# A change to a kernel

A Trainium2 kernel in raw Bass. Each change is traced through the code before it is run; then its result is given, and at the end why.

## The inputs

From the reference program:

~~~python
D_MODEL = 1024
BATCH = 1
SEQ = 512
DEPTH = 2
HEAD_DIM = 64
D_FF = 2816
ROPE_THETA = 10000.0
NORM_EPS = 1e-6
NEG_INF = -1e30
A_HEADS = 4
A_VDIM = 2 * HEAD_DIM
A_OUT = A_HEADS * A_VDIM
A_QBLOCK = 128
A_SIZES = (2 * A_HEADS * HEAD_DIM, 2 * A_HEADS * HEAD_DIM, A_OUT)
A_COLS = sum(A_SIZES)
B_HEADS = 8
B_DIM = B_HEADS * HEAD_DIM
B_W_RANK = 64
B_A_RANK = 64
B_G_RANK = 128
B_GN_EPS = 64e-5
B_SIZES = (B_DIM, B_DIM, B_DIM, B_W_RANK, B_A_RANK, B_G_RANK)
B_COLS = sum(B_SIZES)
AB_COLS = A_COLS + B_COLS
C_HEADS = 8
C_KV_GROUPS = 2
C_HPG = C_HEADS // C_KV_GROUPS
C_OUT = C_HEADS * HEAD_DIM
C_KVW = C_KV_GROUPS * HEAD_DIM
CMP_BLOCK = 32
CMP_STRIDE = 16
CMP_HIDDEN = 256
SLC_BLOCK = 64
N_SELECT = 16
WINDOW = 512
C_QBLOCK = 64
FORCE_BONUS = 1e4
C_SIZES = (C_OUT, C_KVW, C_KVW, C_KVW, C_KVW, C_KVW, C_KVW, 3 * C_HEADS)
C_COLS = sum(C_SIZES)
D_HEADS = 4
D_QK = 64
D_V = 128
D_OUT = D_HEADS * D_V
D_CHUNK = 64
D_CONV = 4
D_COLS = sum(D_SIZES)
N_GROUPS = 4
def setup_inputs(seed=0):
    out = dict(first_inputs(seed))
    for name, value in second_inputs(seed + 1).items():
        if name != "x":
            out[name + "_2"] = value
    return out
def setup_inputs(seed=0):
    import zlib
    import numpy as np
    out = dict(_drawn_inputs(seed))
    spreads = {}
    factors = {'rwkv_lnw': 3.95,
     'nsa_pe_k': 25.54,
     'mlstm_conv_b': 26.28,
     'mlstm_ig_b': 64.0,
     'mlstm_norm': 31.576,
     'mla_q_norm_g_2': 3.056,
     'ffb_norm': 3.367,
     'diff_subln': 3.221,
     'rwkv_lnb': 4.556,
     'mlstm_conv_w': 8.0,
     'mlstm_fg_b': 8.0,
     'nsa_pe_v': 3.671}
    for name, (base, spread) in spreads.items():
        noise = np.random.default_rng([zlib.crc32(name.encode()), seed]).standard_normal(out[name].shape)
        drawn = base * np.exp(spread * noise) if base else spread * noise
        out[name] = jnp.asarray(drawn.astype(out[name].dtype))
    for name, factor in factors.items():
        out[name] = (out[name] * factor).astype(out[name].dtype)
    return out
~~~

## The kernel

This version passes the check below. Parts that the changes do not touch are left out, as marked.

~~~python
from contextlib import ExitStack, contextmanager
import numpy as np
import concourse.bass as bass
from concourse import mybir
F32 = mybir.dt.float32
I32 = mybir.dt.int32
F32R = mybir.dt.float32r
ALU = mybir.AluOpType
ACT = mybir.ActivationFunctionType
AX = mybir.AxisListType
P = 128
T = 512
D = 1024
KT = D // P
# ... lines 15 to 18 left out
HEAD = 64
CHUNK = 2048
class Core:
    def __init__(self, nc, ctx):
        self.nc = nc
        self.ctx = ctx
        self.n = 0
        self.streams = []
        self.loads = [0, 0]
    def sb(self, ctx, name, shape, dt=F32):
        self.n += 1
        return ctx.enter_context(self.nc.sbuf_tensor(f"{name}_{self.n}", shape, dt))
# ... lines 31 to 34 left out
        sems = [nc.alloc_semaphore(f"{s}_{name}_{self.n}") for s in signals.split()]
# ... lines 36 to 41 left out
    def link(ins):
        count[0] += 1
        ins.then_inc(sem, 1)
        eng.wait_ge(sem, count[0])
        return ins
# ... lines 47 to 57 left out
    signals = "high_done split_done weights_used"
    def __init__(self, C, ctx, sems, count):
        self.C, self.count = C, count
        self.high_done, self.split_done, self.weights_used = sems
        self.parts = C.sb(ctx, "weights", [P, 2, 2, CHUNK])
        self.before = list(C.loads)
        for u in range(2):
            C.loads[u] += (count - u + 1) // 2
    def load(self, sp, pair, u, src, first=False):
# ... lines 67 to 88 left out
    signals = "squared added"
    def __init__(self, C, sems, src, ready):
        self.C, self.src, self.ready = C, src, ready
        self.squared, self.added = sems
# ... lines 93 to 98 left out
    def pool(self, pool):
        s = self.C.squares
        for m in range(1, KT - 1):
            pool.wait_ge(self.squared, m + 1)
            if m >= 2:
                pool.wait_ge(self.added, m - 1)
            self.C.nc.gpsimd.tensor_tensor(s[:, 0], s[:, 0], s[:, 1 + (m + 1) % 2], ALU.add).then_inc(self.added, 1)
class Rstd:
    signals = "parts_added total_summed ln_done rstd_done"
    def __init__(self, C, ctx, sems, sums=None, bank=6):
        self.C, self.sums, self.bank = C, sums, bank
        self.parts_added, self.total_summed, self.ln_done, self.rstd_done = sems
        self.rstd = C.sb(ctx, "rstd", [P, T])
        self.early = C.sb(ctx, "early", [P, 1])
# ... lines 113 to 125 left out
    def act(self, act):
        self.C.nc.scalar.activation(self.early[:, :], self.C.eps, ACT.Ln)
        act.wait_ge(self.total_summed, 1)
        self.C.nc.scalar.activation(self.rstd[:, :], self.C.ps[:, self.bank], ACT.Ln, bias=self.C.eps, scale=1.0 / D).then_inc(self.ln_done, 1)
        act.wait_ge(self.ln_done, 1)
        self.C.nc.scalar.activation(self.rstd[:, :], self.rstd[:, :], ACT.Exp, scale=-0.5).then_inc(self.rstd_done, 1)
class Activations:
    signals = "raw_done high_done_h h_done"
    def __init__(self, C, ctx, sems):
        self.C = C
        self.raw_done, self.high_done, self.done = sems
        self.hi, self.lo = C.sb(ctx, "act_high", [P, KT, T]), C.sb(ctx, "act_low", [P, KT, T])
# ... lines 138 to 156 left out
        C = self.C
# ... lines 158 to 164 left out
    signals = "updated post_link renormed squared added post_parts_added post_total_summed post_ln_done post_rstd_done squared_x added_x"
    def __init__(self, C, ctx, sems, post, scale):
        self.C, self.post, self.scale = C, post, scale
# ... lines 168 to 184 left out
        add = self.post[0] == "add"
# ... lines 186 to 193 left out
    def act(self, act):
        if self.post:
            self.rstd.act(act)
            for m in range(KT):
                self.last.square(act, m)
# ... lines 199 to 201 left out
    def pool(self, pool):
        self.sums.pool(pool)
        if self.post:
            pool.wait_ge(self.rstd.rstd_done, 1)
            self.last.pool(pool)
# ... lines 207 to 216 left out
def ffn_stage(C, name, norm, io, scale, taps=None, post=None):
    nc, x, ps = C.nc, C.x, C.ps
    gates = io[name + "_gates"]
    downs = [io[f"{name}_down{half}"] for half in range(2)]
    signals = " ".join((WeightChunks.signals, Rstd.signals, Activations.signals, "conv_link conv_done silu_done product_done high_part_done act_done half_updated", Finish.signals))
    with C.stage(name, signals) as (ctx, blk, sems):
        conv_link, conv_done, silu_done, product_done, high_part_done, act_done, half_updated = sems[10:17]
# ... lines 224 to 229 left out
            conv = C.sb(ctx, "conv", [P, 2, T])
# ... lines 231 to 234 left out
        block = ctx.enter_context(blk)
# ... lines 236 to 364 left out
        def _(pool):
            finish.pool(pool)
# ... lines 367 to 376 left out
def proj_stage(C, name, norm, flat, plan, beside=()):
    nc, x, ps = C.nc, C.x, C.ps
# ... lines 379 to 386 left out
        summed, copied, beside_loaded = sems[10:]
# ... lines 388 to 390 left out
        block = ctx.enter_context(blk)
# ... lines 392 to 432 left out
        def _(dve):
            rstd.dve(dve)
            chunks.low(dve, 0, 0, views[0].shape[1])
            h.dve_norm(dve, norm, rstd)
            for n in range(1, len(plan)):
                chunks.low(dve, n // 2, n % 2, views[n].shape[1])
# ... lines 439 to 444 left out
def out_stage(C, name, w, mixed, post=False):
    nc, ps = C.nc, C.ps
# ... lines 447 to 449 left out
            post = ("add", post, C.sb(ctx, "y", [P, KT, T]))
# ... lines 451 to 453 left out
        block = ctx.enter_context(blk)
        @block.sync
        def _(sp):
            for n in range(2, KT // 2):
                chunks.load(sp, n // 2, n % 2, w[n])
            chunks.load_next(sp)
# ... lines 460 to 495 left out
        def _(pool):
            finish.pool(pool)
# ... lines 498 to 515 left out
    cos, sin = np.ones((P, T), np.float32), np.zeros((P, T), np.float32)
    for r in range(first, P if first == 0 else first + dim):
        a = ang[(r - first) % (dim // 2)]
        cos[r], sin[r] = np.cos(a), np.sin(a)
# ... lines 520 to 546 left out
    C.ps = C.ctx.enter_context(nc.psum_tensor("ps", [P, 8, T], F32))
    C.x = C.sb(C.ctx, "x", [P, KT, T])
    C.consts = C.sb(C.ctx, "consts", list(consts.shape))
    C.squares = C.sb(C.ctx, "squares", [P, 3, T])
    C.raw = C.sb(C.ctx, "raw", [P, 2, CHUNK])
    C.raw_loaded = [nc.alloc_semaphore(f"raw_loaded_{u}") for u in range(2)]
# ... lines 553 to 555 left out
    C.const = C.table = const
    C.ones, C.ident, C.eps = const("ones"), const("ident"), const("eps")
    a = CONSTS["upper"][0]
    C.mask_pair = C.consts[:, a:a + 2 * P]
    C.late = nc.alloc_semaphore("tables_loaded")
    C.late_count = 16
# ... lines 562 to 566 left out
        block = ctx.enter_context(blk)
# ... lines 568 to 578 left out
        def _(act):
            for m in range(KT):
                act.wait_ge(x_loaded[m // 2], 16)
                act.sem_inc(x_ready, 1)
                sums.square(act, m)
        @block.gpsimd
        def _(pool):
            sums.pool(pool)
def store(C, out, src):
    with C.stage("store", "stored") as (ctx, blk, (stored,)):
        block = ctx.enter_context(blk)
        @block.sync
        def _(sp):
            sp.dma_start(out, src[:]).then_inc(stored, 16)
            sp.wait_ge(stored, 16)
Core.setup = setup
Core.store = store
# ... lines 596 to 602 stand in the diff
        @block.tensor
        def _(pe):
            for n, (tile, rot, cos, sin, scale) in enumerate(items):
                rows = tile.shape[0]
                if n >= BANKS:
                    pe.wait_ge(products_done, n - BANKS + 1)
                nc.tensor.matmul(ps[0:rows, n % BANKS], rot[0:rows, 0:rows], tile, start=True, stop=True).then_inc(rotated, 1)
        @block.vector
        def _(dve):
            link = chain(dve, rope_link)
            for n, (tile, rot, cos, sin, scale) in enumerate(items):
# ... lines 614 to 623 stand in the diff
    LAG_T, LAG_V = 2, 3
    units, joins = [], []
    for g, (sums, rows, dest, ob) in enumerate(groups):
        for i in range(NCH):
            for s, (maps, values) in enumerate(sums):
# ... lines 629 to 636 stand in the diff
        denom = C.sb(ctx, "denom", [P, len(units)])
        block = ctx.enter_context(blk)
# ... lines 639 to 641 left out
        def _(pe):
            def scores(u):
                q, k, mask, keys, coef, m, j = units[u]
                if u >= len(S_BANKS):
                    pe.wait_ge(exp_done, u - len(S_BANKS) + 1)
                nc.tensor.matmul(ps[:, bank(u), 0:keys], q, k, start=True, stop=True).then_inc(scores_done, 1)
# ... lines 648 to 680 left out
        def _(dve):
# ... lines 682 to 689 left out
            def probability(u):
# ... lines 691 to 693 left out
                dve.wait_ge(exp_done, u + 1)
# ... lines 695 to 697 left out
                if m == 0:
                    ins = nc.vector.tensor_scalar(p, p, d, None, ALU.mult)
                else:
                    ins = nc.vector.scalar_tensor_tensor(p, p, d, probs[:, (u - 1) % P_RING, 0:keys], ALU.mult, ALU.add)
                if joins[j][4] == u + 1:
                    ins.then_inc(prob_done, 1)
                else:
                    link(ins)
            def copy(j):
                g, i, s, n_sums, end, keys, values = joins[j]
                w = min(P, keys)
                width = (keys + P - 1) // P * P
                dve.wait_ge(transposed, j + 1)
                if j >= T_RING:
                    dve.wait_ge(values_done, j - T_RING + 1)
                nc.vector.tensor_copy(probs_t[0:w, j % T_RING, 0:width], ps[0:w, T_BANKS[j % len(T_BANKS)], 0:width]).then_inc(copied, 1)
            sent = 0
            for u in range(len(units) + 8):
                if u < len(units):
                    largest(u)
                if 1 <= u <= len(units):
                    probability(u - 1)
                while sent < len(joins) and joins[sent][4] <= u - 1:
                    copy(sent)
                    sent += 1
        @block.scalar
        def _(act):
            def exponent(u):
                q, k, mask, keys, coef, m, j = units[u]
                act.wait_ge(max_done, u + 1)
                if j >= 2:
                    done = max([n + 1 for n, x in enumerate(joins) if x[4] <= u - P_RING + 1] + [0])
                    if done:
                        act.wait_ge(transposed, done)
                nc.scalar.activation(probs[:, u % P_RING, 0:keys], ps[:, bank(u), 0:keys], ACT.Exp, bias=negmax[:, u:u + 1],
                                     accum_out=denom[:, u:u + 1]).then_inc(exp_done, 1)
            copied_banks = 0
            ends = [n + 1 for n, x in enumerate(joins) if x[1] == NCH - 1 and x[2] == x[3] - 1 and groups[x[0]][2] is not None]
            for u in range(len(units) + 12):
                if u < len(units):
                    exponent(u)
                while copied_banks < len(ends) and (joins[ends[copied_banks] - 1][4] <= u - 5 or u >= len(units)):
                    g = joins[ends[copied_banks] - 1][0]
                    act.wait_ge(values_done, ends[copied_banks])
# ... lines 742 to 747 stand in the diff
    with C.stage(name, "squared summed logged rstd_done scaled") as (ctx, blk, (squared, summed, logged, rstd_done, scaled)):
        sq = C.sb(ctx, "sq", [P, n, T])
        block = ctx.enter_context(blk)
        @block.scalar
        def _(act):
            for m in range(n):
                nc.scalar.activation(sq[:, m], src[:, m], ACT.Square).then_inc(squared, 1)
            for m in range(n):
                act.wait_ge(summed, m + 1)
                nc.scalar.activation(sq[:, m], ps[:, m], ACT.Ln, bias=eps, scale=1.0 / count).then_inc(logged, 1)
# ... lines 758 to 761 left out
        def _(pe):
            for m in range(n):
                pe.wait_ge(squared, m + 1)
                nc.tensor.matmul(ps[:, m], mat, sq[:, m], start=True, stop=True).then_inc(summed, 1)
# ... lines 766 to 782 left out
        block = ctx.enter_context(blk)
# ... lines 784 to 793 left out
        def _(act):
            act.wait_ge(multiplied, 1)
            nc.scalar.activation(s[:, :], s[:, :], ACT.Exp).then_inc(exped, 1)
# ... lines 797 to 799 left out
    cos, sin, rot = C.const("cos"), C.const("sin"), C.const("rot")
    items = [(qt[:, n], rot, cos, sin, HEAD ** -0.5) for n in range(4)] + [(kt[:, n], rot, cos, sin, 1.0) for n in range(4)]
    rope_stage(C, "diff_rope", items)
    groups = []
# ... lines 804 to 806 left out
        groups.append(([(maps, lambda j, hd=hd: v[:, j, hd * P:(hd + 1) * P])], slice(0, P), mixed[:, hd], hd))
    attention_stage(C, "diff_attn", groups)
    head_norm_stage(C, "diff_norm", mixed[:, 0:4], mixed[:, 0:4], C.ones, P, C.eps, subln, None, 0.8)
LEVELS = 7
# ... lines 811 to 813 left out
    def __init__(self, C, heads, sems, xt, x, y, masked):
        self.C, self.H, self.G = C, heads, heads // 4
        (self.level_masked, self.y_summed, self.y_copied, self.x_summed, self.xt_summed, self.x_updated,
         self.xt_updated, self.start_turned) = sems
        self.xts, self.x, self.y, self.masked = xt, x, y, masked
# ... lines 819 to 825 left out
    def pool(self, eng, c, mt, ready, ready_value):
        eng.wait_ge(ready, ready_value)
        for n in range(1, LEVELS):
            done = (c * (LEVELS - 1) + n - 2) * self.G
            if done > 0:
                eng.wait_ge(self.y_summed, done)
            self.C.nc.gpsimd.tensor_tensor(self.masked[:, n % 2], mt, self.level(n), ALU.mult).then_inc(self.level_masked, 1)
# ... lines 833 to 838 left out
        L = LEVELS - 1
# ... lines 840 to 867 left out
    def act(self, act, c):
        for n in range(LEVELS - 1):
            for g in range(self.G):
                unit = (c * (LEVELS - 1) + n) * self.G + g
                act.wait_ge(self.y_summed, unit + 1)
                self.C.nc.scalar.activation(self.y[:, 4 * g:4 * g + 4], self.bank(0, g), ACT.Copy).then_inc(self.y_copied, 1)
    def dve(self, dve, c):
        nc = self.C.nc
        L = LEVELS - 1
# ... lines 877 to 888 left out
def rwkv(C, ctx, pt, vec, w2, a2, g2, mixed):
    nc, ps = C.nc, C.ps
# ... lines 891 to 909 left out
        block = sctx.enter_context(blk)
# ... lines 911 to 1002 left out
        block = sctx.enter_context(blk)
        jobs = [(src, dst, c) for src, dst in ((v_t, vrow), (k_t, krow), (a, prow)) for c in range(NCH)]
        @block.tensor
        def _(pe):
            for n, (src, dst, c) in enumerate(jobs):
                if n >= 4:
                    pe.wait_ge(turn_copied, n - 3)
                for m in range(4):
                    mm = nc.tensor.transpose(ps[:, 4 + n % 4, m * P:(m + 1) * P], src[:, m, c * P:(c + 1) * P], C.ident)
                mm.then_inc(turned, 1)
        @block.scalar
        def _(act):
            for n, (src, dst, c) in enumerate(jobs):
                act.wait_ge(turned, n + 1)
                nc.scalar.activation(dst[:, c], ps[:, 4 + n % 4], ACT.Copy).then_inc(turn_copied, 1)
        @block.vector
        def _(dve):
            dve.wait_ge(turned, NCH)
            nc.vector.tensor_tensor(v_t, ps[:, 0:4], v_t, ALU.mult).then_inc(v_link, 1)
    y_t = mixed[:, 4:8]
    H = 8
    with C.stage("rwkv_scan", inverse_signals() + " mats_summed mats_ready mats_link rhs_summed rhs_copied u_summed u_copied y_done y_out state_summed state_link state_ready") as (sctx, blk, sems):
        inv_sems, (mats_summed, mats_ready, mats_link, rhs_summed, rhs_copied, u_summed, u_copied, y_done, y_out, state_summed, state_link, state_ready) = sems[:8], sems[8:]
# ... lines 1026 to 1032 left out
        block = sctx.enter_context(blk)
        RHS, U, Y, S = (6, 7), 2, 0, 1
# ... lines 1035 to 1100 left out
        def _(pool):
            for c in range(NCH):
                inv.pool(pool, c, at[:, :, 3], mats_ready, (c + 1) * H)
        @block.scalar
        def _(act):
            for c in range(NCH):
                inv.act(act, c)
                act.wait_ge(rhs_summed, c + 1)
                nc.scalar.activation(rhs[:, :, :, :], ps[:, 6:8, 0:H // 2 * HEAD].rearrange("p a (h v) -> p a h v", v=HEAD), ACT.Copy).then_inc(rhs_copied, 1)
                act.wait_ge(y_done, c + 1)
                nc.scalar.activation(y_t[:, :, c * P:(c + 1) * P], ps[:, Y].rearrange("p (m i) -> p m i", m=4), ACT.Copy).then_inc(y_out, 1)
    with C.stage("rwkv_norm", "mean_summed centred squared var_summed logged rstd_done norm_link") as (sctx, blk, sems):
        mean_summed, centred, squared, var_summed, logged, rstd_done, norm_link = sems
        block = sctx.enter_context(blk)
        @block.tensor
        def _(pe):
            for m in range(4):
                nc.tensor.matmul(ps[:, m], C.const("pairs"), y_t[:, m], start=True, stop=True).then_inc(mean_summed, 1)
            for m in range(4):
                pe.wait_ge(squared, m + 1)
                nc.tensor.matmul(ps[:, 4 + m], C.const("pairs"), e[:, m], start=True, stop=True).then_inc(var_summed, 1)
# ... lines 1122 to 1133 left out
        def _(act):
# ... lines 1135 to 1137 left out
            for m in range(4):
                act.wait_ge(var_summed, m + 1)
                nc.scalar.activation(e[:, m], ps[:, 4 + m], ACT.Ln, bias=C.const("gn_eps"), scale=1.0 / HEAD).then_inc(logged, 1)
# ... lines 1141 to 1174 stand in the diff
    v_cmp = C.sb(ctx, "v_cmp", [P, 2 * HEAD])
    with C.stage("compress", "w1_loaded_k w1_loaded_v w2_loaded stacked_k stacked_v hidden_summed hidden_done cmp_summed cmp_copied gates_done gate_link rotated rope_link") as (sctx, blk, sems):
        w1_loaded_k, w1_loaded_v, w2_loaded, stacked_k, stacked_v, hidden_summed, hidden_done, cmp_summed, cmp_copied, gates_done, gate_link, rotated, rope_link = sems
# ... lines 1178 to 1182 left out
        block = sctx.enter_context(blk)
        @block.sync
        def _(sp):
            for n, loaded in enumerate((w1_loaded_k, w1_loaded_v)):
                sp.dma_start(w1[:, n], weights[n][0].rearrange("(a p) f -> p a f", p=P)).then_inc(loaded, 16)
                sp.dma_start(w2[:, n], weights[n][1].rearrange("(a p) f -> p a f", p=P)).then_inc(w2_loaded, 16)
# ... lines 1189 to 1202 left out
            nc.vector.tensor_tensor(turn[:, 0], k_cmp[:, :], C.table("cos")[:, at], ALU.mult)
            link(nc.vector.tensor_tensor(turn[:, 1], ps[:, 5, 0:N_CMP], C.table("sin")[:, at], ALU.mult))
# ... lines 1205 to 1224 left out
            nc.tensor.matmul(ps[:, 5, 0:N_CMP], C.const("rot"), k_cmp[:, :], start=True, stop=True).then_inc(rotated, 1)
# ... lines 1226 to 1240 left out
    cos, sin, rot = C.table("cos"), C.table("sin"), C.const("rot")
    rope_stage(C, "nsa_rope", [(qt[:, m], rot, cos, sin, HEAD ** -0.5) for m in range(4)] + [(z, rot, cos, sin, 1.0) for z in (ks, kw)])
    groups = []
    for hd in range(8):
        g, m = hd // 4, hd % 4
        rows = slice(64 * g, 64 * g + 64)
        def coef(b, hd=hd):
            return lambda i: gates[:, i, 3 * hd + b:3 * hd + b + 1]
        def causal(k, v, b):
            return ([(qt[rows, m], k[rows], lambda i: C.const("causal"), lambda i: (i + 1) * P, coef(b))],
                    lambda j, g=g: v[:, j, g * HEAD:(g + 1) * HEAD])
        cmp = ([(qt[rows, m], k_cmp[rows], lambda i: C.const("cmp_mask")[:, i * N_CMP:(i + 1) * N_CMP], lambda i: N_CMP, coef(0))],
# ... lines 1253 to 1262 stand in the diff
    with C.stage("mlstm_gates", "gate_link gate_in gate_exp gate_log turned og_done") as (sctx, blk, sems):
        gate_link, gate_in, gate_exp, gate_log, turned, og_done = sems
        tmp = C.sb(sctx, "tmp", [4, 2, T])
        block = sctx.enter_context(blk)
        @block.vector
        def _(dve):
# ... lines 1269 to 1271 left out
            nc.vector.scalar_tensor_tensor(tmp[:, 0], lf, -1.0, lf, ALU.mult, ALU.max).then_inc(gate_in, 1)
# ... lines 1273 to 1283 left out
        def _(act):
            nc.scalar.activation(og, og, ACT.Sigmoid).then_inc(og_done, 1)
            act.wait_ge(gate_in, 1)
            nc.scalar.activation(tmp[:, 1], tmp[:, 0], ACT.Exp, scale=-1.0).then_inc(gate_exp, 1)
            act.wait_ge(gate_exp, 1)
            nc.scalar.activation(tmp[:, 1], tmp[:, 1], ACT.Ln, bias=C.const("one")[0:4]).then_inc(gate_log, 1)
        @block.tensor
        def _(pe):
            pe.wait_ge(gate_link, 6)
            for c in range(NCH):
                mm = nc.tensor.transpose(ps[:, 0, 4 * c:4 * c + 4], g_r[:, c * P:(c + 1) * P], C.ident[0:4, 0:4])
            mm.then_inc(turned, 1)
    with C.stage("mlstm_scan", "rows_spread scores_done clamped exp_done weighed mask_link num_done guard_exp den_link head_done") as (sctx, blk, sems):
        rows_spread, scores_done, clamped, exp_done, weighed, mask_link, num_done, guard_exp, den_link, head_done = sems
        wts = C.sb(sctx, "wts", [P, 3, T])
        guard = C.sb(sctx, "guard", [P, 2, T])
        block = sctx.enter_context(blk)
        M_BANK, G_BANK, S_BANKS, NUM, DEN = 0, 1, (2, 3), (4, 5), (6, 7)
        units = [(h, j) for h in range(4) for j in range(NCH)]
# ... lines 1303 to 1360 left out
        def _(act):
            for u, (h, j) in enumerate(units):
                if j == 0:
# ... lines 1364 to 1366 left out
                    nc.scalar.activation(guard[:, h % 2], ps[:, G_BANK], ACT.Exp, scale=-1.0).then_inc(guard_exp, 1)
                act.wait_ge(clamped, u + 1)
                w = wts[:, u % 3, 0:T - j * P]
                nc.scalar.activation(w, w, ACT.Exp, scale=-1.0).then_inc(exp_done, 1)
    head_norm_stage(C, "mlstm_norm", mixed[:, 4:8], mixed[:, 4:8], C.ones, P, C.eps, norm, og)
# ... lines 1372 to 1384 stand in the diff
        q_in = C.sb(ctx, "q_in", [P, n, T])
# ... lines 1386 to 1389 left out
        block = ctx.enter_context(blk)
        STEPS = LEVELS + 1
        TURN, INC, O = (0, 1, 2, 3), 4, (6, 7)
        def rows(h):
# ... lines 1394 to 1399 left out
            return t.rearrange("p (m o w) -> p m o w", o=2, w=w)[:, :, 1]
# ... lines 1401 to 1406 stand in the diff
            for m in range(n):
                last = nc.vector.tensor_tensor_scan(b[:, m], C.const("run"), lf[:, m], 0.0, ALU.mult, ALU.add)
            last.then_inc(summed_up, 1)
            dve.wait_ge(summed_up, 1)
            for m in range(n):
                bm = b[:, m].rearrange("p (c t) -> p c t", c=NCH)
                end = bm[:, :, P - 1:P].to_broadcast([P, NCH, P])
# ... lines 1414 to 1468 left out
        def _(act):
# ... lines 1470 to 1472 left out
            nc.scalar.activation(k_out[:, :, :], k_out[:, :, :], ACT.Exp).then_inc(out_decayed, 1)
            nc.scalar.activation(states[:, 0, :, 0:NCH], b[:, :, P - 1:T:P], ACT.Exp).then_inc(in_decayed, 1)
            for s in range(LEVELS):
# ... lines 1476 to 1479 left out
                nc.scalar.activation(d[:, :, 0], d[:, :, 0], ACT.Exp, scale=-1.0).then_inc(exp_done, 1)
# ... lines 1481 to 1486 stand in the diff
        def _(pe):
# ... lines 1488 to 1524 left out
def lower_bound_stage(C, name, logits, lb):
    nc = C.nc
    with C.stage(name, "lb_link shifted exped") as (ctx, blk, (lb_link, shifted, exped)):
        t = C.sb(ctx, "t", [P, 2, 2])
        m = C.sb(ctx, "m", [P, 2])
        block = ctx.enter_context(blk)
        @block.vector
        def _(dve):
            link = chain(dve, lb_link)
            link(nc.vector.tensor_tensor(m[:, :], logits[:, 0], logits[:, 1], ALU.max))
            nc.vector.tensor_tensor(t[:, :, :], logits, m[:, :].unsqueeze(1).to_broadcast([P, 2, 2]), ALU.subtract).then_inc(shifted, 1)
# ... lines 1536 to 1538 left out
            link(nc.vector.tensor_tensor(lb, t[:, 1], m[:, :], ALU.mult))
        @block.scalar
        def _(act):
            act.wait_ge(shifted, 1)
            nc.scalar.activation(t[:, :, :], t[:, :, :], ACT.Exp).then_inc(exped, 1)
def hgrn(C, ctx, name, q, f, v, g, lb, out):
    nc = C.nc
    k = C.sb(ctx, "hk", [P, 2, T])
    LN_SHIFT = 50
    with C.stage(name + "_in", "silu_done gates_done k_done q_scaled f_link f_ready log_done") as (sctx, blk, sems):
        silu_done, gates_done, k_done, q_scaled, f_link, f_ready, log_done = sems
# ... lines 1550 to 1552 left out
        block = sctx.enter_context(blk)
        @block.scalar
        def _(act):
            nc.scalar.activation(k[:, :, :], f, ACT.Sigmoid, scale=-1.0).then_inc(k_done, 1)
# ... lines 1557 to 1565 left out
        def _(dve):
# ... lines 1567 to 1577 left out
            link(nc.vector.tensor_scalar(q, q, HEAD ** -0.5, None, ALU.mult))
            dve.wait_ge(log_done, 2)
            link(nc.vector.tensor_scalar(tiny[:, :, :], tiny[:, :, :], 1e-19, None, ALU.is_le))
# ... lines 1581 to 1587 stand in the diff
        gate_summed, gate_link, terms_made, exp_done, log_done = sems
        size = C.sb(sctx, "size", [P, T])
        block = sctx.enter_context(blk)
        @block.tensor
        def _(pe):
            nc.tensor.matmul(ps[:, 0], w_gk2, code, start=True, stop=True).then_inc(gate_summed, 1)
# ... lines 1594 to 1604 left out
        def _(act):
            nc.scalar.activation(g, g, ACT.Silu)
            act.wait_ge(terms_made, 1)
# ... lines 1608 to 1614 stand in the diff
    qh = C.sb(ctx, "qh", [P, 4, T])
    kh = C.sb(ctx, "kh", [P, 4, T])
    v = C.sb(ctx, "v_mla", [P, NCH, 4 * HEAD])
    with C.stage(name + "_in", "squared summed logged rstd_done normed up_summed up_copied kr_copied") as (sctx, blk, sems):
        squared, summed, logged, rstd_done, normed, up_summed, up_copied, kr_copied = sems
        sq = C.sb(sctx, "sq", [P, 3, T])
        block = sctx.enter_context(blk)
# ... lines 1622 to 1660 left out
        def _(dve):
            dve.wait_ge(rstd_done, 1)
            for m in range(2):
                nc.vector.scalar_tensor_tensor(cq[:, m], cq[:, m], q_norm[:, m:m + 1], sq[:, 0], ALU.mult, ALU.mult)
            nc.vector.scalar_tensor_tensor(ckv[:, 0], ckv[:, 0], kv_norm, sq[:, 1], ALU.mult, ALU.mult).then_inc(normed, 1)
            for h in range(4):
                nc.vector.tensor_copy(kh[HEAD:MLA_QK, h], kr[HEAD:MLA_QK])
    cos, sin, rot = C.table("cos_mla"), C.table("sin_mla"), C.const("rot_mla")
    rope_stage(C, name + "_rope", [(qh[0:MLA_QK, h], rot, cos, sin, MLA_QK ** -0.5) for h in range(4)] + [(kh[0:MLA_QK, h], rot, cos, sin, 1.0) for h in range(4)])
    groups = []
    for h in range(4):
# ... lines 1672 to 1680 stand in the diff
    q_in = C.sb(ctx, "q_in", [P, 2, T])
    decay = C.sb(ctx, "decay", [P, 4, NCH, 2, P])
# ... lines 1683 to 1692 left out
        block = sctx.enter_context(blk)
# ... lines 1694 to 1755 left out
        def _(pool):
            pool.wait_ge(apart_exp, 1)
            both = decay[:, :, :, :, :].rearrange("p h c o i -> p (h c) o i")
            for o, mask in ((1, "strict"), (0, "upper")):
                if o == 0:
                    pool.wait_ge(beta_used, 1)
                nc.gpsimd.tensor_tensor(both[:, :, o], both[:, :, 0], C.const(mask).unsqueeze(1).to_broadcast([P, 4 * NCH, P]), ALU.mult).then_inc(beta_used, 1)
# ... lines 1763 to 1782 left out
    with C.stage(name, inverse_signals() + " mats_summed mats_ready mats_link turned turn_copied zv_summed rhs_ready d_summed d_copied state_summed state_ready y_done y_out") as (sctx, blk, sems):
        inv_sems, (mats_summed, mats_ready, mats_link, turned, turn_copied, zv_summed, rhs_ready, d_summed, d_copied, state_summed, state_ready, y_done, y_out) = sems[:8], sems[8:]
# ... lines 1785 to 1791 left out
        block = sctx.enter_context(blk)
        ZV, DEL, S, Y = (6, 7), 2, 1, 0
# ... lines 1794 to 1872 left out
        def _(pool):
            for b in range(NCH // 2):
                inv.pool(pool, b, mt(b), mats_ready, 4 * (b + 1))
# ... lines 1876 to 1888 left out
    def __init__(self):
        self.at, self.width, self.shapes = {}, 0, {}
# ... lines 1891 to 1894 left out
        shape = self.shapes[name]
# ... lines 1896 to 1901 left out
def on_rows(a, rows=P):
# ... lines 1903 to 1950 left out
            qt, kt, v = (C.sb(qkv, n, [P, 4, T]) for n in ("qt", "kt", "v"))
# ... lines 1952 to 1964 left out
def first_mixers_odd(C, V, io, mixed):
    with ExitStack() as ctx:
        qk, og, vm = C.sb(ctx, "qk", [P, 4, T]), C.sb(ctx, "og", [P, 4, T]), C.sb(ctx, "vm", [P, NCH, 512])
        li, lf = C.sb(ctx, "li", [4, T]), C.sb(ctx, "lf", [4, T])
        qt, kc, vc, ks, kw = (C.sb(ctx, n, [P, k, T]) for n, k in (("qt", 4), ("kc", 1), ("vc", 1), ("ks", 1), ("kw", 1)))
        v_both = C.sb(ctx, "v_both", [P, NCH, 2 * P])
        vs, vw = v_both[:, :, 0:P], v_both[:, :, P:2 * P]
        gates = C.sb(ctx, "gates", [P, NCH, 24])
        outs = [t_outs([qt[:, 2 * n], qt[:, 2 * n + 1]]) for n in range(2)] + [t_outs([kc[:, 0], vc[:, 0]]), t_outs([ks[:, 0], kw[:, 0]])]
        outs += [row_outs(2 * P, [v_both[:, c] for c in range(NCH)])]
        outs += [row_outs(24, [gates[:, c] for c in range(NCH)]) + [((24, 28), None, li[:, :]), ((28, 32), None, lf[:, :])]]
        outs += [t_outs([qk[:, 2 * n], qk[:, 2 * n + 1]]) for n in range(2)]
# ... lines 1977 to 1985 stand in the diff
    pieces = [whole(0), whole(1), whole(3), whole(2), whole(4), whole(6), [(s[10], 160), (s[7], 16), (s[15], 8)], whole(8), whole(9)]
    return pieces + [whole(12), whole(13), whole(14), whole(17)]
def second_mixers(C, V, io, layer, lb, mixed):
    L = str(layer)
    with ExitStack() as ctx:
        qkv, z = C.sb(ctx, "qkv", [P, 6, T]), C.sb(ctx, "z", [P, 2, T])
        beta, alpha = C.sb(ctx, "beta", [4, T]), C.sb(ctx, "alpha", [4, T])
        with ExitStack() as inner:
            aq, af, cq = (C.sb(inner, n, [P, 2, T]) for n in ("aq", "af", "cq"))
            g_ab = C.sb(inner, "g_ab", [P, 4, T])
            ag, bg = g_ab[:, 0:2], g_ab[:, 2:4]
            bq, bk, ckv = (C.sb(inner, n, [P, 1, T]) for n in ("bq", "bk", "ckv"))
            kr, code = C.sb(inner, "kr", [P, T]), C.sb(inner, "code", [16, T])
            av, bv = C.sb(inner, "av", [P, NCH, 256]), C.sb(inner, "bv", [P, NCH, 256])
            w_gk2, w_ukv = C.sb(inner, "w_gk2", [16, P]), C.sb(inner, "w_ukv", [P, 512])
            w_uq = mixed[:, 6:8].rearrange("p m t -> p (m t)")[:, 0:768].rearrange("p (a f) -> p a f", a=2)
            outs = [t_outs([d[:, 0], d[:, 1]]) for d in (aq, af, ag)]
            outs += [row_outs(256, [av[:, c] for c in range(NCH)]), t_outs([bq[:, 0], bk[:, 0]]), row_outs(256, [bv[:, c] for c in range(NCH)])]
            outs += [[((0, P), None, ckv[:, 0]), ((P - 64, P + 32), None, kr[64:96], 64), ((160, 176), None, code[:, :]),
                      ((176, 180), None, beta[:, :]), ((180, 184), None, alpha[:, :])]]
            outs += [t_outs([d[:, 0], d[:, 1]]) for d in (bg, cq)]
# ... lines 2007 to 2020 stand in the diff
    for layer, name, proj in ((0, "ab", ab), (1, "cd", cd)):
# ... lines 2022 to 2027 left out
        C = Core(nc, ctx)
        C.streams = first_chunks(io)
        vecs = C.sb(ctx, "vecs", [P, vectors.width])
        lb = C.sb(ctx, "lb", [P, 2])
        C.setup(io["consts"], io["x_t"], vecs[:, :], io["vecs"])
        def V(name):
            return vectors.view(vecs, name)
# ... lines 2035 to 2041 left out
                mixed = C.sb(mctx, "mixed", [P, KT, T])
# ... lines 2043 to 2051 left out
                    mixed = C.sb(mctx, "mixed", [P, KT, T])
# ... lines 2053 to 2076 left out
    for name, (shape, a) in parts.items():
# ... lines 2078 to 2080 left out
def kernel(**inputs):
# ... lines 2082 to 2085 left out
    io = {n: nc.dram_tensor("in_" + n, a.shape, F32, kind="ExternalInput").ap() for n, a in arrays.items()}
    io["out"] = nc.dram_tensor("out_0", (P, KT, T), F32, kind="ExternalOutput").ap()
# ... lines 2088 to 2091 left out
~~~

## The check

Each version is built for the chip and then run in the instruction-level simulator with its race detector on. The run must end, and the outputs must be finite and agree with the reference within bounds. A version can fail by a data race, a semaphore race, a deadlock, NaN or inf, wrong values, a read of memory that it has not written, or a refusal by the build. The simulator fills memory that was never written with NaN and refuses most reads of bytes that still belong to an earlier tile. The race detector takes semaphore waits and drains, with what follows from them, as order. Queue order serves between TensorE's matmuls and transposes, except in the row-tile case below; on another engine it does not order a compute instruction's write after an earlier compute instruction's read, whatever the distance. It also counts as data races, when nothing orders them, two engines on one PSUM bank and 32-partition quadrant, reads included; two matmuls from different row tiles of one tiling mode into one bank and quadrant; and two Pool instructions in which different Q7 cores both read or both write the same 16 partitions, the cores being counted from each operand's start partition. A wait on an engine's compute instruction covers its earlier compute instructions. Most reads of SBUF or PSUM bytes last written under another tensor's name are refused, padding included.

## Change 1, to the kernel above

~~~diff
--- before.py
+++ after.py
@@ -596,7 +596,7 @@
 def rope_stage(C, name, items):
     nc, ps = C.nc, C.ps
     BANKS = 4
-    with C.stage(name, "rotated products_done rope_link") as (ctx, blk, (rotated, products_done, rope_link)):
+    with C.stage(name, "rotated cos_done products_done rope_link") as (ctx, blk, (rotated, cos_done, products_done, rope_link)):
         by_cos = C.sb(ctx, "by_cos", [P, 2, T])
         by_sin = C.sb(ctx, "by_sin", [P, 2, T])
         block = ctx.enter_context(blk)
@@ -614,10 +614,42 @@
                 rows = tile.shape[0]
                 a, b = by_cos[0:rows, n % 2], by_sin[0:rows, n % 2]
                 dve.wait_ge(rotated, n + 1)
-                nc.vector.scalar_tensor_tensor(a, tile, scale, cos[0:rows], ALU.mult, ALU.mult)
                 link(nc.vector.scalar_tensor_tensor(b, ps[0:rows, n % BANKS], scale, sin[0:rows], ALU.mult, ALU.mult))
+                dve.wait_ge(cos_done, n + 1)
                 nc.vector.tensor_tensor(tile, a, b, ALU.add).then_inc(products_done, 1)
-def attention_stage(C, name, groups):
+        @block.gpsimd
+        def _(pool):
+            for n, (tile, rot, cos, sin, scale) in enumerate(items):
+                rows = tile.shape[0]
+                if n >= 2:
+                    pool.wait_ge(products_done, n - 1)
+                nc.gpsimd.scalar_tensor_tensor(by_cos[0:rows, n % 2], tile, scale, cos[0:rows], ALU.mult, ALU.mult).then_inc(cos_done, 1)
+class Convolution:
+    signals = "conv_link conv_done"
+    def __init__(self, C, ctx, sems, items):
+        self.C, self.items = C, items
+        self.conv_link, self.conv_done = sems
+        if items:
+            self.acc = C.sb(ctx, "conv_acc", [P, len(items), T])
+    def pool(self, pool):
+        eng = self.C.nc.gpsimd
+        link = chain(pool, self.conv_link)
+        for n, (src, dst, taps, bias) in enumerate(self.items):
+            y = self.acc[:, n]
+            if bias is None:
+                link(eng.tensor_scalar(y, src, taps[-1], None, ALU.mult))
+            else:
+                link(eng.tensor_scalar(y, src, taps[-1], bias, ALU.mult, ALU.add))
+            for d in range(1, len(taps)):
+                ins = eng.scalar_tensor_tensor(y[:, d:T], src[:, 0:T - d], taps[-1 - d], y[:, d:T], ALU.mult, ALU.add)
+                if d < len(taps) - 1:
+                    link(ins)
+            ins.then_inc(self.conv_done, 1)
+    def act(self, act):
+        for n, (src, dst, taps, bias) in enumerate(self.items):
+            act.wait_ge(self.conv_done, n + 1)
+            self.C.nc.scalar.activation(dst, self.acc[:, n], ACT.Silu)
+def attention_stage(C, name, groups, conv=()):
     nc, ps = C.nc, C.ps
     S_BANKS, T_BANKS, O_BANKS = (0, 1, 2), (3, 4, 5), (6, 7)
     P_RING, T_RING = 4, 3
@@ -629,8 +661,9 @@
                 for m, (q, k, mask, keys, coef) in enumerate(maps):
                     units.append((q[:, i * P:(i + 1) * P], k[:, 0:keys(i)], mask(i), keys(i), coef and coef(i), m, len(joins)))
                 joins.append((g, i, s, len(sums), len(units), keys(i), values))
-    with C.stage(name, "scores_done max_link max_done exp_done prob_link prob_done transposed copied values_done out_copied") as (ctx, blk, sems):
-        scores_done, max_link, max_done, exp_done, prob_link, prob_done, transposed, copied, values_done, out_copied = sems
+    with C.stage(name, "scores_done max_link max_done exp_done prob_link prob_done transposed copied values_done out_copied " + Convolution.signals) as (ctx, blk, sems):
+        scores_done, max_link, max_done, exp_done, prob_link, prob_done, transposed, copied, values_done, out_copied = sems[:10]
+        conv = Convolution(C, ctx, sems[10:], conv)
         probs = C.sb(ctx, "probs", [P, P_RING, T])
         probs_t = C.sb(ctx, "probs_t", [P, T_RING, T])
         negmax = C.sb(ctx, "negmax", [P, len(units)])
@@ -742,6 +775,10 @@
                     dest, ob = groups[g][2], O_BANKS[groups[g][3] % 2]
                     nc.scalar.activation(dest, ps[0:dest.shape[0], ob], ACT.Copy).then_inc(out_copied, 1)
                     copied_banks += 1
+            conv.act(act)
+        @block.gpsimd
+        def _(pool):
+            conv.pool(pool)
 def head_norm_stage(C, name, src, dst, mat, count, eps, weights, gates, scale=1.0):
     nc, ps = C.nc, C.ps
     n = src.shape[1]
@@ -1141,34 +1178,8 @@
             for m in range(4):
                 act.wait_ge(logged, m + 1)
                 nc.scalar.activation(e[:, m], e[:, m], ACT.Exp, scale=-0.5).then_inc(rstd_done, 1)
-def conv_stage(C, name, items, act_func=ACT.Silu):
-    nc = C.nc
-    with C.stage(name, "conv_link conv_done activated") as (ctx, blk, (conv_link, conv_done, activated)):
-        acc = C.sb(ctx, "acc", [P, 2, T])
-        block = ctx.enter_context(blk)
-        @block.vector
-        def _(dve):
-            link = chain(dve, conv_link)
-            for n, (src, dst, taps, bias) in enumerate(items):
-                y = acc[:, n % 2]
-                if n >= 2:
-                    dve.wait_ge(activated, n - 1)
-                if bias is None:
-                    link(nc.vector.tensor_scalar(y, src, taps[-1], None, ALU.mult))
-                else:
-                    link(nc.vector.tensor_scalar(y, src, taps[-1], bias, ALU.mult, ALU.add))
-                for d in range(1, len(taps)):
-                    ins = nc.vector.scalar_tensor_tensor(y[:, d:T], src[:, 0:T - d], taps[-1 - d], y[:, d:T], ALU.mult, ALU.add)
-                    if d < len(taps) - 1:
-                        link(ins)
-                ins.then_inc(conv_done, 1)
-        @block.scalar
-        def _(act):
-            for n, (src, dst, taps, bias) in enumerate(items):
-                act.wait_ge(conv_done, n + 1)
-                nc.scalar.activation(dst, acc[:, n % 2], act_func).then_inc(activated, 1)
 N_CMP = (T - 32) // 16 + 1
-def sparse_attention(C, ctx, qt, kc, vc, ks, vs, kw, vw, gates, weights, mixed):
+def sparse_attention(C, ctx, qt, kc, vc, ks, vs, kw, vw, gates, weights, mixed, conv):
     nc, ps = C.nc, C.ps
     NB = 2 * N_CMP
     k_cmp = C.sb(ctx, "k_cmp", [P, N_CMP])
@@ -1253,10 +1264,9 @@
                lambda j, g=g: v_cmp[0:N_CMP, g * HEAD:(g + 1) * HEAD])
         half = slice(64 * (hd % 2), 64 * (hd % 2) + 64)
         groups.append(([cmp, causal(ks, vs, 1), causal(kw, vw, 2)], half, mixed[:, hd // 2] if hd % 2 else None, hd // 2))
-    attention_stage(C, "nsa_attn", groups)
-def mlstm(C, ctx, qk, v, li, lf, og, taps, bias, ig_b, fg_b, norm, mixed):
+    attention_stage(C, "nsa_attn", groups, conv)
+def mlstm(C, ctx, qk, v, li, lf, og, ig_b, fg_b, norm, mixed):
     nc, ps = C.nc, C.ps
-    conv_stage(C, "mlstm_conv", [(qk[:, m], qk[:, m], [taps[:, m, j:j + 1] for j in range(4)], bias[:, m:m + 1]) for m in range(4)])
     rowsb = C.sb(ctx, "gate_rows", [4, 4, T])
     b_r, g_r, m_r, s_r = (rowsb[:, n] for n in range(4))
     g_col = C.sb(ctx, "g_col", [P, NCH, 4])
@@ -1372,13 +1382,14 @@
 def log_sigmoid_terms(C, dve, link, z, tmp, made):
     link(C.nc.vector.scalar_tensor_tensor(tmp, z, -1.0, z, ALU.mult, ALU.max))
     C.nc.vector.tensor_scalar(z, z, 0.0, None, ALU.min).then_inc(made, 1)
-def gla_stage(C, name, dk, q, k, lf, v, out):
+def gla_stage(C, name, dk, q, k, lf, v, out, conv=()):
     nc, ps = C.nc, C.ps
     n = q.shape[1]
     with C.stage(name, "scan_link summed_up at_cleared dist_done exp_done level_ready level_summed level_taken in_decayed in_ready out_dist "
-                 "out_decayed out_ready turned turn_copied inc_summed state_link states_ready o_summed") as (ctx, blk, sems):
+                 "out_decayed out_ready turned turn_copied inc_summed state_link states_ready o_summed " + Convolution.signals) as (ctx, blk, sems):
         (scan_link, summed_up, at_cleared, dist_done, exp_done, level_ready, level_summed, level_taken, in_decayed, in_ready, out_dist,
-         out_decayed, out_ready, turned, turn_copied, inc_summed, state_link, states_ready, o_summed) = sems
+         out_decayed, out_ready, turned, turn_copied, inc_summed, state_link, states_ready, o_summed) = sems[:19]
+        conv = Convolution(C, ctx, sems[19:], conv)
         b = C.sb(ctx, "b", [P, n, T])
         dist = C.sb(ctx, "dist", [P, 2, n, T])
         pair = C.sb(ctx, "pair", [P, 2, n, T])
@@ -1401,6 +1412,7 @@
         @block.gpsimd
         def _(pool):
             nc.gpsimd.memset(at[:, :, :, :], 0.0).then_inc(at_cleared, 1)
+            conv.pool(pool)
         @block.vector
         def _(dve):
             link = chain(dve, scan_link)
@@ -1481,6 +1493,7 @@
             for c in range(NCH):
                 act.wait_ge(turned, c + 1)
                 nc.scalar.activation(k_row[:, c], ps[:, TURN[c], 0:n * P], ACT.Copy).then_inc(turn_copied, 1)
+            conv.act(act)
             act.wait_ge(o_summed, 1)
             nc.scalar.activation(out, ps[:, O[0]:O[1] + 1], ACT.Copy)
         @block.tensor
@@ -1581,7 +1594,7 @@
             link(nc.vector.tensor_scalar(low[:, :, :], low[:, :, :], -LN_SHIFT * float(np.log(2.0)), None, ALU.add))
             link(nc.vector.copy_predicated(f, tiny[:, :, :].bitcast(I32), low[:, :, :]))
     gla_stage(C, name, HEAD, q, k[:, :, :], f, v, out)
-def gla(C, ctx, name, q, k, v, code, g, w_gk2, b_gk, out):
+def gla(C, ctx, name, q, k, v, code, g, w_gk2, b_gk, out, conv):
     nc, ps = C.nc, C.ps
     lf = C.sb(ctx, "lf", [P, 1, T])
     with C.stage(name + "_in", "gate_summed gate_link terms_made exp_done log_done") as (sctx, blk, sems):
@@ -1608,7 +1621,7 @@
             nc.scalar.activation(size[:, :], size[:, :], ACT.Exp, scale=-1.0).then_inc(exp_done, 1)
             act.wait_ge(exp_done, 1)
             nc.scalar.activation(size[:, :], size[:, :], ACT.Ln, bias=C.const("one")).then_inc(log_done, 1)
-    gla_stage(C, name, HEAD // 2, q, k, lf[:, :, :], v, out)
+    gla_stage(C, name, HEAD // 2, q, k, lf[:, :, :], v, out, conv)
 MLA_QK = 96
 def mla(C, ctx, name, cq, ckv, kr, q_norm, kv_norm, w_uq, w_ukv, out):
     nc, ps = C.nc, C.ps
@@ -1672,9 +1685,8 @@
         maps = [(qh[0:MLA_QK, h], kh[0:MLA_QK, h], lambda i: C.const("causal"), lambda i: (i + 1) * P, None)]
         groups.append(([(maps, lambda j, h=h: v[:, j, h * HEAD:(h + 1) * HEAD])], slice(64 * (h % 2), 64 * (h % 2) + 64), out[:, h // 2] if h % 2 else None, h // 2))
     attention_stage(C, name, groups)
-def gated_delta(C, ctx, name, qkv, z, beta, alpha, taps, a_log, dt_bias, norm, out):
+def gated_delta(C, ctx, name, qkv, z, beta, alpha, a_log, dt_bias, norm, out):
     nc, ps = C.nc, C.ps
-    conv_stage(C, name + "_conv", [(qkv[:, m], qkv[:, m], [taps[:, m, j:j + 1] for j in range(4)], None) for m in range(6)])
     q, k, v = qkv[:, 0:2], qkv[:, 2:4], qkv[:, 4:6]
     qb = C.sb(ctx, "qb", [P, 2, 2, T])
     k_in, k_out = C.sb(ctx, "k_in", [P, 2, T]), C.sb(ctx, "k_out", [P, 2, T])
@@ -1977,9 +1989,11 @@
         outs += [row_outs(256, [vm[:, c, 256 * n:256 * n + 256] for c in range(NCH)]) for n in range(2)]
         outs += [t_outs([og[:, 2 * n], og[:, 2 * n + 1]]) for n in range(2)]
         proj_stage(C, "cd", V("mix_norm1"), io["cd_w_in"], list(zip(cd_pieces(), outs)))
+        taps, bias = V("mlstm_taps"), V("mlstm_bias")
         weights = [(io["nsa_w1_" + kind], io["nsa_w2_" + kind], V("pe_" + kind)) for kind in "kv"]
-        sparse_attention(C, ctx, qt, kc[:, 0], vc[:, 0], ks[:, 0], vs, kw[:, 0], vw, gates, weights, mixed)
-        mlstm(C, ctx, qk, vm, li[:, :], lf[:, :], og[:, :, :], V("mlstm_taps"), V("mlstm_bias"), V("ig_b")[0:4], V("fg_b")[0:4], V("mlstm_norm"), mixed)
+        sparse_attention(C, ctx, qt, kc[:, 0], vc[:, 0], ks[:, 0], vs, kw[:, 0], vw, gates, weights, mixed,
+                         [(qk[:, m], qk[:, m], [taps[:, m, j:j + 1] for j in range(4)], bias[:, m:m + 1]) for m in range(4)])
+        mlstm(C, ctx, qk, vm, li[:, :], lf[:, :], og[:, :, :], V("ig_b")[0:4], V("fg_b")[0:4], V("mlstm_norm"), mixed)
 def second_pieces():
     s = starts((256, 256, 256, 256, 128, 128, 256, 16, 256, 256, 128, 32, 256, 256, 256, 4, 4, 256))
     whole = lambda n: [(s[n], 256)]
@@ -2007,14 +2021,16 @@
             outs += [t_outs([qkv[:, 2 * n], qkv[:, 2 * n + 1]]) for n in range(3)] + [t_outs([z[:, 0], z[:, 1]])]
             proj_stage(C, "in" + L, V("pre_mix_g" + L), io["in" + L], list(zip(second_pieces(), outs)),
                        [(w_gk2, io["gla_w_gk2_2"][layer]), (w_ukv, io["mla_w_ukv_2"][layer]), (w_uq, io["mla_w_uq_2"][layer].rearrange("(a p) f -> p a f", p=P))])
+            gdn_taps = V("gdn_taps" + L)
             with ExitStack() as one:
                 hgrn(C, one, "hgrn" + L, aq[:, :, :], af[:, :, :], av, g_ab[:, 0:2], lb, mixed[:, 0:2])
             with ExitStack() as one:
-                gla(C, one, "gla" + L, bq[:, :, :], bk[:, :, :], bv, code[:, :], g_ab[:, 2:4], w_gk2[:, :], V("gla_b" + L), mixed[:, 2:4])
+                gla(C, one, "gla" + L, bq[:, :, :], bk[:, :, :], bv, code[:, :], g_ab[:, 2:4], w_gk2[:, :], V("gla_b" + L), mixed[:, 2:4],
+                    [(qkv[:, m], qkv[:, m], [gdn_taps[:, m, j:j + 1] for j in range(4)], None) for m in range(6)])
             head_norm_stage(C, "gated_norm" + L, mixed[:, 0:4], mixed[:, 0:4], C.const("pairs"), HEAD, C.eps, V("gated_norm_g" + L), g_ab[:, :, :])
             with ExitStack() as one:
                 mla(C, one, "mla" + L, cq[:, :, :], ckv[:, :, :], kr[:, :], V("mla_q_norm" + L), V("mla_kv_norm" + L), w_uq, w_ukv[:, :], mixed[:, 4:6])
-        gated_delta(C, ctx, "gdn" + L, qkv, z[:, :, :], beta[:, :], alpha[:, :], V("gdn_taps" + L), V("gdn_a_log" + L)[0:4], V("gdn_dt" + L)[0:4], V("gdn_norm_g" + L), mixed[:, 6:8])
+        gated_delta(C, ctx, "gdn" + L, qkv, z[:, :, :], beta[:, :], alpha[:, :], V("gdn_a_log" + L)[0:4], V("gdn_dt" + L)[0:4], V("gdn_norm_g" + L), mixed[:, 6:8])
 def first_chunks(io):
     ab, cd = (proj_chunks(io[n + "_w_in"], pieces)[0:2] for n, pieces in (("ab", AB_PIECES), ("cd", cd_pieces())))
     order = []
~~~

### Trace

1. The diff, hunk by hunk.
- `rope_stage`: new semaphore `cos_done`; the product into `by_cos` moves from Vector to Pool; Vector waits `cos_done` before the add.
- New class `Convolution`: Pool computes taps into `conv_acc` `[P, len(items), T]`; ScalarE writes `dst` with Silu; semaphores `conv_link`, `conv_done`.
- `attention_stage`: argument `conv`, two more semaphores, `conv.act` after the copy loop, a Pool block.
- `conv_stage` deleted; `sparse_attention`, `mlstm`, `gla`, `gated_delta` change signatures.
- `gla_stage`: same additions, Pool after the memset, ScalarE before `act.wait_ge(o_summed, 1)`.
- Callers: mLSTM taps go to `nsa_attn` (4 items on `qk`), `gdn_taps` to the gla stage (6 items on `qkv`).

2. Rope, slots of `by_cos`. Pool writes slot `n % 2`; Vector's add reads it. For n = 0 and 1 Pool has no wait, and the slots are fresh. At n = 2 it has `pool.wait_ge(products_done, n - 1)`, so 1: add 0, the last reader of slot 0, is complete. At n = 5 it waits for 4, which add 3 raises, the reader of slot 1. At n = 7 it waits for 6, raised by add 5. The reuse is ordered. The earlier Pool write of that slot is also ordered, since add n-2 waited `cos_done` n-1.

3. Rope, the read side. Vector: `dve.wait_ge(cos_done, n + 1)` and then the add. Pool raises `cos_done` once per item, in order, so n + 1 means product n is written. The same wait covers Pool's read of `tile`, which the add overwrites. PE's read of `tile` is covered by `dve.wait_ge(rotated, n + 1)`. No item repeats a tile, so Pool running ahead reads tiles that no add has written.

4. Does `by_sin` lose an order when the first Vector product goes? The write of slot n follows the read by add n-2 on the same engine, where queue order is not enough. Item n-1's `link(...)` waits on its sine product, issued after add n-2, and a wait covers earlier instructions. For n = 2 the link at n = 1 covers add 0. The suspicion closes. The add also has the sine product behind a link.

5. Rope deadlock: Pool at n needs add n-2; add n-2 needs Pool's n-2, sine n-2 and matmul n-2. PE at n = 4 waits `products_done` 1. No dependency points forward.

6. Rope operands on Pool. `tile`, `by_cos[0:rows]` and `cos[0:rows]` are all SBUF; the PSUM operand stays with Vector in the sine product. This matters because GpSimd has no PSUM access, as the Trainium skill states on its PSUM page. Rows are 128, or 96 for mla (`qh[0:MLA_QK, h]`), all starting at partition 0, so core k sees partitions 16k onward in every operand. No two Pool instructions put different cores on one group of 16 partitions.

7. Is `cos` loaded before Pool's read? The table's load is signalled by `tables_loaded`; the waiting line is left out. The printed rope blocks never wait for it on PE or Vector either, so any wait is in an earlier stage. Whether it reaches Pool depends on the barrier in `C.stage`, whose body is left out. The printed `store` and the final unsignalled copy `nc.scalar.activation(out, ...)` in `gla_stage` show that later stages rely on the end of a stage for cross-engine order.

8. `Convolution.pool`, first item with four taps: the multiply is linked (`conv_link` 1), d = 1 linked (2), d = 2 linked (3), d = 3 raises `conv_done` to 1. Each read of `y` follows a waited write. Before d = 1 writes `y[:, 1:T]`, the multiply has completed, so element 0 stays valid. Item 1 begins without waiting for d = 3 of item 0, but uses another `acc` slot and another `src`. With six items the last `conv_link` value is 18 and `conv_done` ends at 6. Slots are as many as items, so removing `activated` removes no needed reuse wait.

9. `Convolution.act`: `act.wait_ge(self.conv_done, n + 1)` and then it writes `dst`, which is `src` of the same item. The last tap is the last Pool read of that `src`, and earlier taps were linked. Pool never reads item n again, and item n+1 reads a different `m`. No race. Width: `y[:, d:T]` and `src[:, 0:T - d]` are both 512 - d.

10. Are the Pool operations legal? `tensor_scalar` and `scalar_tensor_tensor` take SBUF tensors and fp32 `[P, 1]` scalars from `vecs`. Two pointer scalars (tap and bias) share fp32. The Trainium skill's GPSIMD page discourages elementwise work there for speed but does not say that these two instructions are unavailable. The printed Pool code so far uses only `tensor_tensor`, so support by the builder is not proven; this remains open.

11. `attention_stage`. Signals are ten plus `conv_link conv_done`; `sems[:10]` and `sems[10:]` give 10 and 2. With `conv=()` no buffer is created, and both loops are empty. In `nsa_attn`, does anything else touch `qk`? The groups use `qt`, `ks`, `kw`, `k_cmp`, values, gates and `mixed`; `qk` is a separate tensor, filled by `proj_stage`. ScalarE runs `conv.act` after all exponent units and bank copies, so its wait blocks nothing upstream, and Pool waits only on its own link. No cycle. `mlstm` reads `qk` in the later `mlstm_scan` stage.

12. `gla_stage`. The tuple lists 19 names; the string gives 19 plus 2. Counting the first string line: `scan_link` to `out_dist` is 11; the second adds 8, from `out_decayed` to `o_summed`; 19 agrees. Pool raises `at_cleared` before the convolution, so the clear is not delayed. ScalarE does `turn_copied` first, then waits for `conv_done` 1 to 6. PE's output needs work issued earlier on ScalarE, and only the final copy comes after. Pool depends on no one, so the wait ends.

13. Lifetimes: `qkv` belongs to the outer `ctx` of `second_mixers`; projection fills it before gla. hgrn, mla and `head_norm_stage` take other tensors. `gated_delta` now starts with convolved values, as before. The mapping of `m` to taps is unchanged: `gdn_taps[:, m, j:j + 1]`.

14. Space: `conv_acc` adds 8 KiB in `nsa_attn` and 12 KiB in gla. In gla n = 1; `b`, `dist`, `pair` and `q_in` are 2 + 4 + 4 + 2 = 12 KiB, where hgrn's n = 2 takes 24 KiB with the same residents. The growth is about what hgrn already holds; the total cannot be formed.

15. Weighing. Values keep the same formula, and every moved read has a wait. The riskiest new access is ScalarE's in-place write of `qk` and `qkv` against Pool's tap reads, closed by `act.wait_ge(self.conv_done, n + 1)`; in rope it is slot reuse, closed by `products_done, n - 1`. The remaining doubt is a build refusal of `scalar_tensor_tensor` on Pool, which no printed line settles. The forecast is a pass.

Verdict before the run: it passes the check (chance of passing: 69 in 100).

### Result

The version was refused by the build.

~~~text
ValueError: I-2654: Engine Pool is invalid for TensorScalarPtr instruction. Must be DVE. A scalar_tensor_tensor runs only on the Vector engine (DVE), and the compiler refuses the program. Use nc.vector.scalar_tensor_tensor
  line 1969, in first_mixers_even: diff_attention(C, qkv, qt, kt, v, V("lam"), V("subln"), mixed)
  line 839, in diff_attention: rope_stage(C, "diff_rope", items)
  line 620, in rope_stage: @block.gpsimd
  line 626, in _: nc.gpsimd.scalar_tensor_tensor(by_cos[0:rows, n % 2], tile, scale, cos[0:rows], ALU.mult, ALU.mult).then_inc(cos_done, 1)
~~~

## Trying a fix

The message says that a TensorScalarPtr instruction is invalid on Pool and that `scalar_tensor_tensor` runs only on Vector. Change 1 set it off by putting rope's cosine product on `nc.gpsimd.scalar_tensor_tensor`. Step 10 left this support open. `Convolution.pool` has the same slip in `eng.scalar_tensor_tensor`. Its `eng.tensor_scalar` with pointer taps may be the same instruction kind, which the message leaves unsettled. A repair can keep both computations on Pool, in the `tensor_tensor` form that printed Pool code already uses. In rope, Pool can multiply `tile` by `cos`, and Vector's closing instruction can apply `scale` to `a` while adding `b`. In the convolution each later tap needs a product buffer and a linked add, with tap and bias broadcast along the free dimension.

~~~diff
--- before.py
+++ after.py
@@ -617,5 +617,5 @@
                 link(nc.vector.scalar_tensor_tensor(b, ps[0:rows, n % BANKS], scale, sin[0:rows], ALU.mult, ALU.mult))
                 dve.wait_ge(cos_done, n + 1)
-                nc.vector.tensor_tensor(tile, a, b, ALU.add).then_inc(products_done, 1)
+                nc.vector.scalar_tensor_tensor(tile, a, scale, b, ALU.mult, ALU.add).then_inc(products_done, 1)
         @block.gpsimd
         def _(pool):
@@ -624,5 +624,5 @@
                 if n >= 2:
                     pool.wait_ge(products_done, n - 1)
-                nc.gpsimd.scalar_tensor_tensor(by_cos[0:rows, n % 2], tile, scale, cos[0:rows], ALU.mult, ALU.mult).then_inc(cos_done, 1)
+                nc.gpsimd.tensor_tensor(by_cos[0:rows, n % 2], tile, cos[0:rows], ALU.mult).then_inc(cos_done, 1)
 class Convolution:
     signals = "conv_link conv_done"
@@ -632,4 +632,5 @@
         if items:
             self.acc = C.sb(ctx, "conv_acc", [P, len(items), T])
+            self.product = C.sb(ctx, "conv_product", [P, T])
     def pool(self, pool):
         eng = self.C.nc.gpsimd
@@ -637,10 +638,10 @@
         for n, (src, dst, taps, bias) in enumerate(self.items):
             y = self.acc[:, n]
-            if bias is None:
-                link(eng.tensor_scalar(y, src, taps[-1], None, ALU.mult))
-            else:
-                link(eng.tensor_scalar(y, src, taps[-1], bias, ALU.mult, ALU.add))
+            link(eng.tensor_tensor(y, src, taps[-1].to_broadcast([P, T]), ALU.mult))
+            if bias is not None:
+                link(eng.tensor_tensor(y, y, bias.to_broadcast([P, T]), ALU.add))
             for d in range(1, len(taps)):
-                ins = eng.scalar_tensor_tensor(y[:, d:T], src[:, 0:T - d], taps[-1 - d], y[:, d:T], ALU.mult, ALU.add)
+                link(eng.tensor_tensor(self.product[:, d:T], src[:, 0:T - d], taps[-1 - d].to_broadcast([P, T - d]), ALU.mult))
+                ins = eng.tensor_tensor(y[:, d:T], self.product[:, d:T], y[:, d:T], ALU.add)
                 if d < len(taps) - 1:
                     link(ins)
~~~

Every arithmetic instruction on Pool in the changed code is now `tensor_tensor` on SBUF from partition 0. `product` is rewritten only after the previous add: within an item that add is linked, and across items the next item's linked first multiply covers it. `conv_link` ends at 28 in `nsa_attn` and 36 in gla. The buffer adds 2 KiB per partition to each of those stages. Rounding shifts slightly. The main doubts are space and the broadcast views; a pass is expected. Chance of passing: 85 in 100.

The patched version passed the check.

The run confirms that the build accepts the `tensor_tensor` forms on Pool and that the values stay within bounds; the patched version was not run on a chip. The patch cures the fault and keeps both computations on Pool, at the price of `conv_product` and more Pool instructions per tap. It does not show whether `eng.tensor_scalar` with pointer taps had to go, since no run tried that alone.

## Why change 1 failed

The deciding rule comes from the build's message: a `scalar_tensor_tensor` belongs to Vector, whatever its operands and waits. Before the change the rope product was on `nc.vector`, and so were the convolution taps in `conv_stage`, so the rule was never touched. The second instance, in `Convolution.pool`, was not reached by the failing build; by the same rule it would be refused too (not run alone).

On a chip. The build refuses this version, so no program exists and nothing reaches a chip.

The trace in hindsight. Step 15 went wrong. Step 10 names the deciding doubt and ends "support by the builder is not proven; this remains open", yet step 15 forecast a pass over that open point. Step 6 checked only memory and partitions of the rope product, not whether Pool may execute the instruction.

The printed code gave a hint: the passing kernel's visible Pool instructions are `tensor_tensor` and one `memset`, while every printed `scalar_tensor_tensor` is on `nc.vector`. Step 10 said "only `tensor_tensor`" and so missed the `memset` in `gla_stage`. That pattern is a warning and not a proof; the rule itself comes from the message.

The ordering checks in steps 2 to 5, 8 and 9 hold against the printed waits, and the patched version passed with the rope waits unchanged.

To carry over. When work moves from Vector to Pool, check each instruction kind against what Pool accepts, apart from memory and order; `scalar_tensor_tensor` must stay on Vector, while `tensor_tensor` with `ALU.mult` or `ALU.add` on fp32 SBUF operands from partition 0, as in the patch, is accepted on Pool, with its memory and order still to be checked.
